# A change to a kernel

A Trainium2 kernel in raw Bass. Each change is traced through the code before it is run; then its result is given, and at the end why.

## The inputs

From the reference program:

~~~python
D_MODEL = 2048
BATCH = 1
SEQ = 256
DEPTH = 1
D_MIX = D_MODEL
D_LRU = D_MIX // 2
D_RET = D_MIX - D_LRU
LRU_BLOCKS = 8
LRU_BLOCK_W = D_LRU // LRU_BLOCKS
CONV_W = 4
LRU_C = 8.0
RET_HEADS = 8
RET_HD = D_RET // RET_HEADS
CHUNK = 128
ROPE_BASE = 10000.0
D_FF = ((8 * D_MODEL + 3 * 256 - 1) // (3 * 256)) * 256
EPS = 1e-6
SPLITS = (D_LRU, 2 * D_LRU, 2 * D_LRU + D_RET, 2 * D_LRU + 2 * D_RET, 2 * D_LRU + 3 * D_RET)
D_IN = 2 * D_LRU + 4 * D_RET
GRID_W = 64
CTX_LEN = 256
D_SGU = D_MODEL // 4
SGU_HEADS = 4
SGU_HD = D_SGU // SGU_HEADS
SGU_CHUNK = 128
D_MLSTM = D_MODEL // 2
MLSTM_HEADS = 4
MLSTM_HD = D_MLSTM // MLSTM_HEADS
MLSTM_CHUNK = 128
QK_CONV = 3
D_POOL = D_MODEL // 4
POOL_WINDOWS = (2, 4, 8, 16)
POOL_GC = D_POOL // len(POOL_WINDOWS)
N_GATES = 2 * 2 * MLSTM_HEADS
OFF_U = 0
OFF_V = OFF_U + D_SGU
OFF_P = OFF_V + D_SGU
OFF_Q = OFF_P + D_POOL
OFF_O = OFF_Q + D_MLSTM
OFF_K = OFF_O + D_MLSTM
OFF_VM = OFF_K + D_MLSTM
OFF_G = OFF_VM + D_MLSTM
def setup_inputs(seed=0):
    out = dict(first_inputs(seed))
    for name, value in second_inputs(seed + 1).items():
        if name != "x":
            out[name + "_2"] = value
    return out
def setup_inputs(seed=0):
    import zlib
    import numpy as np
    out = dict(_drawn_inputs(seed))
    spreads = {}
    factors = {'ln1_w': 2.794,
     'conv_b': 3.105,
     'gate_a_b': 64.0,
     'gate_x_b': 55.733,
     'ret_gn_w': 6.287,
     'ln2_w': 3.99,
     'final_norm_w': 2.784,
     'ctx_2': 4.078,
     'c_ctx_2': 4.571,
     'ada_b_2': 2.953,
     'norm_mix_2': 4.089,
     'norm_ffn_2': 18.908,
     'sgu_norm_2': 8.0,
     'sgu_b_2': 4.675,
     'mlstm_norm_2': 42.419,
     'pool_scale_2': 3.384,
     'qk_conv_2': 3.285}
    for name, (base, spread) in spreads.items():
        noise = np.random.default_rng([zlib.crc32(name.encode()), seed]).standard_normal(out[name].shape)
        drawn = base * np.exp(spread * noise) if base else spread * noise
        out[name] = __import__('jax').numpy.asarray(drawn.astype(out[name].dtype))
    for name, factor in factors.items():
        out[name] = (out[name] * factor).astype(out[name].dtype)
    return out
~~~

## The kernel

This version passes the check below. Parts that the changes do not touch are left out, as marked.

~~~python
from contextlib import ExitStack
import numpy as np
import concourse.bass as bass
from concourse import mybir
ALU = mybir.AluOpType
ACT = mybir.ActivationFunctionType
AX = mybir.AxisListType
F32 = mybir.dt.float32
F32R = mybir.dt.float32r
U32 = mybir.dt.uint32
I32 = mybir.dt.int32
P = 128
NB = 2
T = NB * P
D = 2048
KT = D // P
EPS = 1e-6
CW = 512
# ... lines 19 to 27 left out
W_IN_TILES = 6144 // CW
W_IN_HEAD = 2
D_FF = 5632
FT = D_FF // CW
# ... lines 32 to 36 left out
MH = 4
MD = 256
# ... lines 39 to 42 left out
W2_TILES = O_G // CW
W2_ORDER = (0, 1, 2, 3, 4, 7, 8, 9, 10, 5, 6)
W2_HEAD = 3
CTX_TILES = 2 * D_ML // CW
NG = 16
VA = MD + 1
NKEY = 128
PH = 8
TOPK = 16
SLOTS = PH * TOPK
GATH = 8
GROUPS = 4
GH = PH // GROUPS
GSTEP = SLOTS // GROUPS
# ... lines 57 to 62 stand in the diff
FF_LAST = "aad" * 4
S_IN = 0
S_OUT = S_IN + W_IN_TILES * CPT
S_FFN = S_OUT + OUT_TILES * CPT
S_STEP = S_FFN + len(FF_FIRST)
S_LAST = S_STEP + (FT - 1) * len(FF_STEP)
S_CTX = S_LAST + len(FF_LAST)
S_IN2 = S_CTX + CTX_TILES * CPT
S_OUT2 = S_IN2 + W2_TILES * CPT
S_WQ = S_OUT2 + OUT_TILES * CPT
NCH = S_WQ + OUT_TILES * CPT
Q_IN = 0
Q_OUT = Q_IN + W_IN_TILES
Q_FFN = Q_OUT + OUT_TILES
# ... lines 77 to 79 left out
Q_WQ = Q_OUT2 + OUT_TILES
COL, NCOL = {}, 0
for _name, _w in (("ln1", KT), ("ln2", KT), ("ba", LB), ("bx", LB), ("conv", CONV_W * LB), ("convb", LB), ("lam", LB),
                  ("gnw", HEADS), ("nmix", KT), ("nffn", KT), ("ada_b", 6 * KT), ("qkconv", 3 * 2 * MB), ("mlnorm", MB),
                  ("pscale", len(PW)), ("c", KT), ("cctx", KT), ("sgub", SH), ("bgate", 4), ("xi", HEADS),
                  ("zeta", HEADS), ("sel", 2), ("iota", TOPK)):
# ... lines 86 to 92 left out
def lin(const, i=None, step=0):
    return const if i is None else i * step + const
def build(nc, a, out):
    with ExitStack() as ctx:
        sems = {}
        def sem(name):
            if name not in sems:
                sems[name] = ctx.enter_context(nc.semaphore(name))
            return sems[name]
        class Chain:
            def __init__(self, eng, name):
                self.eng, self.sem, self.n = eng, sem(name), 0
            def mark(self, ins):
                self.n += 1
                ins.then_inc(self.sem, 1)
            def sync(self):
                self.eng.wait_ge(self.sem, self.n)
            def __call__(self, ins):
                self.mark(ins)
                self.sync()
        region, words = {}, 0
        for name, n in (("ident", P), ("cols", 512), ("modt", 12 * KT), ("small", 512), ("X", NB * D), ("UH", KT * T),
                        ("UL", KT * T), ("RAW", SLOTS_W * D), ("WH", SLOTS_W * D), ("P", 12288),
# ... lines 116 to 118 left out
        arena = ctx.enter_context(nc.sbuf_tensor("arena", [P, words], F32))
        arena_at = nc.lookup_mloc(arena).addr
        def view(name, where, off, shape, dt=F32):
            return nc.alloc_sbuf_tensor_at(name, [P] + shape, dt, offset=arena_at + 4 * (region[where] + off))
        ident = view("ident", "ident", 0, [P])
        cols = view("cols", "cols", 0, [512])
        modt = view("modt", "modt", 0, [6 * KT, 2])
        X = view("X", "X", 0, [NB, D])
        UH = view("UH", "UH", 0, [KT, T], F32R)
        UL = view("UL", "UL", 0, [KT, T], F32R)
# ... lines 129 to 135 stand in the diff
        small_at = [0]
        def tiny(name, shape, dt=F32):
            n = int(np.prod(shape))
            v = view(name, "small", small_at[0], shape, dt)
            small_at[0] += -(-n // 8) * 8
            assert small_at[0] <= 512
            return v
        def col(name, j=0, n=1, rows=P):
            o, w = COL[name]
            assert j + n <= w
            return cols[0:rows, o + j:o + j + n]
        ss = tiny("ss", [NB])
        ms = tiny("ms", [NB])
        rms = tiny("rms", [NB])
# ... lines 150 to 159 left out
        acc_free_act, acc_free_dve = sem("acc_free_act"), sem("acc_free_dve")
        Pin = view("Pin", "P", 0, [NB, 6144])
        XN = view("XN", "TMP", 0, [NB, D])
# ... lines 163 to 207 left out
        XN2 = view("XN2", "P", 0, [NB, D])
# ... lines 209 to 219 left out
        gb1 = view("gb1", "TMP", 0, [D])
        gb2 = view("gb2", "TMP", D, [D])
        g_tmp = view("g_tmp", "MISC", 0, [NB, CW])
        sc_row = view("sc_row", "P", 4096, [D])
        sh_row = view("sh_row", "P", 6144, [D])
        q_tok = view("q_tok", "P", 8192, [2, NB, CW])
        q_t = view("q_t", "P", 10240, [2, 2 * GH, T])
        key_s = [view("key_s0", "C", 0, [2 * PH, NKEY]), view("key_s1", "TMP", 0, [2 * PH, NKEY])]
        cand = view("cand", "C", 2048, [GH, TOPK, TOPK])
        hot = view("hot", "C", 2048 + GH * TOPK * TOPK, [GH, TOPK, TOPK])
        top_v = view("top_v", "MISC", 0, [2 * GH, TOPK])
        top_i = view("top_i", "MISC", 64, [2 * GH, TOPK], U32)
        top_f = view("top_f", "MISC", 128, [2 * GH, TOPK])
        best_v = view("best_v", "MISC", 192, [GH, TOPK])
        best_i = view("best_i", "MISC", 224, [GH, TOPK], U32)
        pick_i = view("pick_i", "MISC", 256, [GSTEP], U32)
        pick_f = view("pick_f", "MISC", 288, [GSTEP])
        exp_f = [view(f"exp_f{i}", "MISC", 320 + 32 * i, [GSTEP]) for i in range(2)]
        soft = view("soft", "TMP", 4096, [NB * PH])
        idx = view("idx", "TMP", 4096 + SLOTS, [NB, SLOTS], U32)
        gate_w = view("gate_w", "TMP", 4096 + SLOTS * 3, [NB, SLOTS])
# ... lines 241 to 247 stand in the diff
        n_ml = tiny("n_ml", [2, NB])
        dcy = tiny("dcy", [2, NB])
        co = tiny("co", [5, 2, NB, MH])
        den = tiny("den", [2])
        l_ms = [tiny(f"l_ms{i}", [NB * MH]) for i in range(3)]
        def lat_half(o):
            return lambda b: P2[:, b // 4, o + (b % 4) * T:o + (b % 4 + 1) * T]
        l_rows = [P2[0:MH, 0, 512 * i:512 * (i + 1)].rearrange("p (d t) -> p d t", d=2) for i in range(3)] + \
                 [P2[0:MH, 1, 512 * i:512 * (i + 1)].rearrange("p (d t) -> p d t", d=2) for i in range(3)]
# ... lines 257 to 277 left out
        norm_of = ((X, XN), (X, XN), (X, XN), (ctx_x, ctx_n), (X, XN2), (X, XN2))
# ... lines 279 to 286 left out
        def hdim(x):
            return x[:, :].unsqueeze(2)
        block = ctx.enter_context(nc.Block())
        @block.sync
        def _(sp):
            sp.dma_start(X[:, :, :], a["x"].rearrange("o (b p) d -> p (o b) d", p=P)).then_inc(sem("x_landed"), 16)
# ... lines 293 to 303 left out
            sp.dma_start(out.rearrange("o (b p) d -> p (o b) d", p=P), X[:, :, :]).then_inc(sem("out_stored"), 16)
            sp.wait_ge(sem("out_stored"), 16)
        @block.gpsimd
        def _(pool):
# ... lines 308 to 316 left out
            pool.dma_start(fnw[:, :], a["fnw"].partition_broadcast(P)).then_inc(sem("fnw_landed"), 16)
            pool.wait_ge(sem("x2_ready"), 1)
            pool.dma_start(ctx_x[:, :, :], a["ctx"].rearrange("o (b p) d -> p (o b) d", p=P)).then_inc(
                sem("ctx_landed"), 16)
            pool.wait_ge(sem("ctx_done"), 1)
            pool.dma_start(sgu_n[:, :], a["sgu_n"].partition_broadcast(P)).then_inc(sem("sgu_n_landed"), 16)
            for table, g0, b in (("u_tab", 0, 0), ("u_tab", SLOTS, 1), ("v_tab", 2 * SLOTS, 0), ("v_tab", 3 * SLOTS, 1)):
                with pool.Fori(0, GROUPS) as i:
                    if g0 < 2 * SLOTS:
                        pool.wait_ge(sem("idx_ready"), lin(b * GROUPS + 1, i, 1))
                        pool.sem_inc(sem("gathers"), 1)
                    for s in range(GSTEP):
                        if s % GATH == 0:
                            pool.tensor_copy(step_idx[:, s // GATH, :], idx[:, b, bass.ds(lin(s, i, GSTEP), GATH)]).then_inc(
                                sem("step_idx_ready"), 1)
                            pool.wait_ge(sem("step_idx_ready"), lin(g0 // GATH + s // GATH + 1, i, GSTEP // GATH))
                        pool.wait_ge(sem("row_used"), lin(g0 + s + 1, i, GSTEP))
                        pool.sem_inc(sem("gathers"), 1)
# ... lines 335 to 337 left out
                        ).then_inc(sem(f"row_landed{s % GATH}"), 16)
        @block.tensor
        def _(pe):
# ... lines 341 to 354 left out
            def tile(n, q, par, i=None, per=0, qper=0, work=iter(())):
                pe.wait_ge(acc_free_act, lin(q + 1, i, qper))
                pe.wait_ge(acc_free_dve, lin(q + 1, i, qper))
# ... lines 358 to 387 left out
            def lru():
                pe.wait_ge(acc_free_act, Q_IN + W_IN_HEAD + 2)
                pe.wait_ge(acc_free_dve, Q_IN + W_IN_HEAD + 2)
# ... lines 391 to 393 left out
                pe.wait_ge(acc_free_dve, Q_IN + 4 + 2)
# ... lines 395 to 411 left out
            pe.wait_ge(acc_free_dve, Q_OUT + 2)
# ... lines 413 to 448 left out
            def step(kinds, n, i=None, tile=0, down=0):
                m = dict.fromkeys(kinds, 0)
                for p, kind in enumerate(kinds):
                    at, k = n + p, m[kind]
                    m[kind] += 1
                    if k == 0 and kind in "gu":
                        q = Q_FFN + 2 * tile + "gu".index(kind)
                        pe.wait_ge(acc_free_act, lin(q + 1, i, 2))
                        pe.wait_ge(acc_free_dve, lin(q + 1, i, 2))
# ... lines 458 to 473 left out
                    else:
                        if k == 0:
                            pe.wait_ge(sem("ffT_ready"), lin(CK * (down + 1), i, CK))
                        pe.wait_ge(sem("down_added"), lin(2 + OUT_TILES * down + k - 1, i, OUT_TILES))
# ... lines 478 to 509 left out
            def gate_rows(s):
                pe.wait_ge(sem("g_row_ready"), s + 1)
                for typ in range(2):
                    for d in range(2):
                        g0 = (2 * d + typ) * MH
# ... lines 515 to 554 left out
            pe.wait_ge(sem("down_added"), 2 + FT * OUT_TILES)
            norm_turned(3, 2, ctx_n)
            u_ready(2)
            def context():
# ... lines 559 to 563 left out
                pe.wait_ge(acc_free_dve, Q_CTX + CTX_TILES // 2 + 2)
# ... lines 565 to 570 left out
            pe.wait_ge(acc_free_dve, Q_IN2 + 2)
# ... lines 572 to 581 left out
            def rows_kept(tiles):
                pe.wait_ge(acc_free_act, Q_IN2 + tiles + 2)
                pe.wait_ge(acc_free_dve, Q_IN2 + tiles + 2)
# ... lines 585 to 687 left out
            def queries():
                pe.wait_ge(sem("spread_ready"), 16)
                yield from pause(5)
                for t in range(OUT_TILES):
                    pe.wait_ge(acc_free_act, Q_WQ + t + 3)
                    pe.wait_ge(acc_free_dve, Q_WQ + t + 3)
# ... lines 694 to 696 left out
                    if t:
                        pe.wait_ge(sem("key_s_ready"), 2 * t)
# ... lines 699 to 706 left out
        def _(act):
            chain = Chain(act, "act_chain")
            def hi(n, i=None, per=0):
# ... lines 710 to 712 left out
                act.activation(WH[:, n % SLOTS_W, :], raw[:, n % SLOTS_W, :], ACT.Copy).then_inc(hi_ready, 1)
# ... lines 714 to 732 left out
            def to(dst, width):
                def evacuate(par, t):
                    act.activation(dst(t), ACC[par][0][:, 0:width], ACT.Copy).then_inc(acc_free_act, 1)
                return evacuate
            def nothing(par, t):
                act.sem_inc(acc_free_act, 1)
            def norm_rows(call):
                x, xn = norm_of[call]
                act.wait_ge(sem("norm_begins"), call + 1)
                act.activation(xn[:, 1, :], x[:, 1, :], ACT.Square, accum_out=ss[:, 1:2]).then_inc(sem("ss_ready"), 1)
                act.wait_ge(sem("ms_ready"), call + 1)
                act.activation(rms[:, :], ms[:, :], ACT.Sqrt).then_inc(sem("rms_ready"), 1)
                act.wait_ge(sem("rinv_ready"), call + 1)
                act.activation(xn[:, 1, :], x[:, 1, :], ACT.Copy, scale=rinv[:, 1:2]).then_inc(sem("xn_ready"), 1)
            def norm_turned(rows, call, scale, bias=None, normed=False):
                if not normed:
                    norm_rows(rows)
                for j in range(8):
                    act.wait_ge(sem("xn_turned"), 8 * call + j + 1)
                    for m in range(2):
                        k = 2 * j + m
                        src = ALLB[j][:, m * T:(m + 1) * T]
                        if bias is None:
                            ins = act.activation(UH[:, k, :], src, ACT.Copy, scale=scale(k))
                        else:
                            ins = act.activation(UH[:, k, :], src, ACT.Identity, scale=scale(k), bias=bias(k))
                        ins.then_inc(sem("uh_ready"), 1)
# ... lines 760 to 764 left out
            act.activation(lam_t[1][:, :], lam_t[0][:, :], ACT.Exp, scale=-1.0).then_inc(sem("lam_exp"), 1)
            for m in range(LEAD):
                hi(m)
            act.sem_inc(acc_free_act, 2)
# ... lines 769 to 771 left out
            def lru():
                yield
                for j in range(4):
                    act.wait_ge(sem("lru_x_turned"), j + 1)
                    act.activation(lru_x[:, 2 * j:2 * j + 2, CONV_W - 1:],
                                   DB[j][:, :].rearrange("p (b t) -> p b t", t=T), ACT.Copy).then_inc(sem("lru_x_ready"), 1)
                yield from pause(9)
                for j in range(4):
                    act.wait_ge(sem("lru_g_turned"), j + 1)
                    act.activation(lru_g[:, 2 * j:2 * j + 2, :], DB[j][:, :].rearrange("p (b t) -> p b t", t=T),
                                   ACT.Gelu_apprx_tanh).then_inc(sem("lru_g_ready"), 1)
# ... lines 783 to 799 left out
                for b in range(LB):
                    act.activation(rg(b), rg(b), ACT.Exp, scale=n_col[:, b:b + 1]).then_inc(sem("lru_a_ready"), 1)
# ... lines 802 to 805 left out
                act.activation(lru_b[:, :, :], lru_b[:, :, :], ACT.Sqrt).then_inc(sem("lru_root"), 1)
            linear_among(S_IN, Q_IN, W_IN_HEAD, W_IN_TILES, to_pin, lru())
            act.wait_ge(sem("lru_y_ready"), 1)
            act.activation(UH[:, 0:LB, :], lru_g[:, :, :], ACT.Copy).then_inc(sem("lru_yh_ready"), 1)
            for j in range(8):
                act.wait_ge(sem("qk_turned"), j + 1)
                qk = half(j // 4)
                for m in range(2):
                    ins = act.activation(qk(2 * (j % 4) + m), (DB if j < 4 else bank[0:4])[j % 4][:, m * T:(m + 1) * T],
                                         ACT.Copy)
                ins.then_inc(sem("qk_ready"), 1)
            act.wait_ge(sem("ret_kv"), 1)
            for j in range(2):
                act.activation(ret_r[:, 4 * j:4 * j + 4, :], DB[j][:, :].rearrange("p (h e) -> p h e", e=P),
                               ACT.Copy).then_inc(sem("ret_r_ready"), 1)
            act.activation(Pin[:, :, C_G:C_G + 1024], Pin[:, :, C_G:C_G + 1024], ACT.Silu).then_inc(sem("ret_gate"), 1)
            act.wait_ge(sem("gn_var"), 1)
            act.activation(gn[1][:, :], gn[0][:, :], ACT.Sqrt).then_inc(sem("gn_root"), 1)
# ... lines 824 to 830 left out
            act.activation(cond[:, :, 0:2], csil[:, :, :], ACT.Copy).then_inc(sem("cond_hi"), 1)
            norm_turned(1, 1, lambda k: col("ln2", k))
            def step(kinds, n, i=None, tile=0):
                m = dict.fromkeys(kinds, 0)
                for p, kind in enumerate(kinds):
                    hi(n + LEAD + p, i, len(FF_STEP))
                    m[kind] += 1
                    if kind == "g" and m[kind] == CPT:
# ... lines 839 to 841 left out
                        for b in range(NB):
                            ins = act.activation(ff_g[:, b, :], ACC[0][b][:, :], ACT.Silu)
                        ins.then_inc(acc_free_act, 2)
                    if kind == "a" and m[kind] % CPT == 0:
# ... lines 846 to 849 left out
                        act.activation(ada_rows[0:4, t, :], ACC[0][t][0:4, :], ACT.Copy).then_inc(sem("ada_rows_ready"), 1)
            def turned(i=None, nth=0):
                act.wait_ge(sem("ff_turned"), lin(nth + 1, i, 1))
                for k in range(CK):
                    act.activation(FH[:, k, :], bank[2 + k // 2][:, (k % 2) * T:(k % 2 + 1) * T], ACT.Copy).then_inc(
# ... lines 855 to 862 left out
            def pads(name, base, banks, pad, done):
                for j in range(4):
                    act.wait_ge(sem(name), base + j + 1)
                    act.activation(pad[:, 2 * j:2 * j + 2, 1:T + 1], banks[j][:, :].rearrange("p (b t) -> p b t", t=T),
                                   ACT.Copy).then_inc(sem(done), 1)
            def keys_turned(S, banks):
                pads("k_turned", 4 * S.s, banks, S.pad, "k_pad_ready")
            def keys_silu(S):
                act.wait_ge(sem("k_conv"), S.s + 1)
                for b in range(MB):
                    ins = act.activation(S.kT(b), S.kT(b), ACT.Silu)
                    if b == MB // 2 - 1:
                        yield
                ins.then_inc(sem("k_silu"), 1)
# ... lines 877 to 883 left out
            def gate_weights(s):
                act.wait_ge(sem("tables_landed"), 16 * 6)
                act.activation(wg_h[s][:, :, :], wg[:, :, :], ACT.Copy).then_inc(sem("wg_hi"), 1)
# ... lines 887 to 890 left out
            def gate_rows(S):
# ... lines 892 to 903 left out
                act.sem_inc(sem("rows_exp"), 1)
# ... lines 905 to 921 left out
            def to_p2(par, t):
                act.activation(P2[:, 0, W2_ORDER[t] * CW:(W2_ORDER[t] + 1) * CW], ACC[par][0][:, :], ACT.Copy).then_inc(
# ... lines 924 to 926 left out
            def mixers():
                act.wait_ge(acc_free_dve, Q_IN2 + W2_HEAD + 2)
                act.activation(P2[:, :, O_U:O_P], P2[:, :, O_U:O_P], ACT.Gelu_apprx_tanh).then_inc(sem("sgu_gelu"), 1)
                yield from pause(2)
                for g in range(len(PW)):
                    act.wait_ge(sem("pool_ps"), g // 2 * 2 + 2)
                    act.activation(pool_d[:, g, :], DB[g // 2][:, (g % 2) * T:(g % 2 + 1) * T], ACT.Copy).then_inc(
                        sem("pool_d_ready"), 1)
                act.wait_ge(sem("sgu_ms"), 1)
                act.activation(rms[:, :], ms[:, :], ACT.Sqrt).then_inc(sem("sgu_root"), 1)
# ... lines 937 to 942 left out
                for k in range(4):
                    act.wait_ge(sem("sgu_turned"), k // 2 + 1)
                    act.activation(sgu_t[:, k, :], DB[k // 2][:, (k % 2) * T:(k % 2 + 1) * T], ACT.Copy).then_inc(
# ... lines 946 to 957 left out
                for b in range(MB):
                    ins = act.activation(qT(b), qT(b), ACT.Silu)
                    if b == 3:
                        yield
                ins.then_inc(sem("q_silu"), 1)
# ... lines 963 to 969 left out
            for step, d, n in L.steps:
                def weights(h):
# ... lines 972 to 974 left out
                    act.activation(wb[:, h % 2, :], DB[h % 2][:, 0:P], ACT.Exp, bias=co[:, 0, d, n, h:h + 1]).then_inc(
# ... lines 976 to 987 left out
            for g in range(len(PW)):
                act.activation(UH[:, 12 + g, :], pool_y[:, g, :], ACT.Copy).then_inc(sem("yh2_ready"), 1)
            for k in range(4):
                act.activation(UH[:, k, :], sgu_t[:, k, :], ACT.Copy).then_inc(sem("yh2_ready"), 1)
            act.wait_ge(sem("ml_ms"), 1)
            act.activation(l_ms[1][:, :], l_ms[0][:, :], ACT.Sqrt).then_inc(sem("ml_root"), 1)
            for j in range(4):
                act.wait_ge(sem("ml_turned"), j + 1)
                for m in range(2):
                    b = 2 * j + m
                    act.activation(UH[:, 4 + b, :], DB[j][:, m * T:(m + 1) * T], ACT.Copy, scale=col("mlnorm", b)).then_inc(
                        sem("yh2_ready"), 1)
            def spread(q, dst):
                for j in range(4):
                    act.wait_ge(sem("spread_ps"), 4 * q + j + 1)
                    act.activation(dst[:, j * CW:(j + 1) * CW], DB[j][:, :], ACT.Copy).then_inc(sem("spread_ready"), 1)
            spread(0, gb1)
            spread(1, gb2)
            linear(S_OUT2, Q_OUT2, OUT_TILES, nothing)
# ... lines 1007 to 1010 left out
            def to_q(par, t):
                if t >= 2:
                    act.wait_ge(sem("pq_turned"), 2 * (t - 1))
                act.activation(q_tok[:, t % 2, 0, :], ACC[par][0][:, :], ACT.Copy).then_inc(acc_free_act, 1)
            def queries():
                yield from pause(6)
                for t in range(OUT_TILES):
                    for j in range(2):
                        act.wait_ge(sem("pq_turned"), 2 * t + j + 1)
                        act.activation(q_t[:, t % 2, 2 * j:2 * j + 2, :], DB[j][:, :].rearrange("p (b t) -> p b t", t=T),
                                       ACT.Copy).then_inc(sem("q_t_ready"), 1)
                    yield from pause(2)
                    for b in range(NB):
                        act.wait_ge(sem("key_ps"), NB * t + b + 1)
                        act.activation(key_s[b][:, 2 * GH * t:2 * GH * (t + 1), :],
                                       DB[2 + b][:, :].rearrange("p (b t) -> p b t", t=NKEY), ACT.Copy).then_inc(
# ... lines 1027 to 1040 stand in the diff
            def lo(n, i=None, per=0):
                if i is None and n >= NCH:
                    return
                dve.wait_ge(hi_ready, lin(n + 1, i, per))
                dve.tensor_tensor(WL[:, n % SLOTS_W, :], raw[:, n % SLOTS_W, :], WH[:, n % SLOTS_W, :].bitcast(F32),
                                  ALU.subtract).then_inc(lo_ready, 1)
            def tile(n, evacuate, i=None, per=0, work=iter(())):
                for m in range(CPT):
                    lo(n + LEAD + m, i, per)
                    next(work, None)
                dve.wait_ge(split_used, lin(n + CPT, i, per))
                evacuate()
            def linear(n0, q0, tiles, evacuate):
                pairs = tiles // 2
                last = n0 + tiles * CPT == NCH
                with dve.Fori(0, pairs - last) as i:
# ... lines 1057 to 1065 left out
            def to(dst, width):
                def evacuate(par, t):
                    dve.tensor_copy(dst(t), ACC[par][1][:, 0:width]).then_inc(acc_free_dve, 1)
                return evacuate
            def add_to_x(par, t):
                for b in range(NB):
                    x = X[:, b, bass.ds(t * CW, CW)]
                    ins = dve.tensor_tensor(x, ACC[par][b][:, :], x, ALU.add)
                ins.then_inc(acc_free_dve, 1)
            def norm_rows(call):
                x, xn = norm_of[call]
                dve.sem_inc(sem("norm_begins"), 1)
                link(dve.tensor_tensor_reduce(xn[:, 0, :], x[:, 0, :], x[:, 0, :], 1.0, 0.0, ALU.mult, ALU.add, ss[:, 0:1]))
                dve.wait_ge(sem("ss_ready"), call + 1)
                dve.tensor_scalar(ms[:, :], ss[:, :], 1.0 / D, EPS, ALU.mult, ALU.add).then_inc(sem("ms_ready"), 1)
                dve.wait_ge(sem("rms_ready"), call + 1)
                dve.reciprocal(rinv[:, :], rms[:, :]).then_inc(sem("rinv_ready"), 1)
                dve.wait_ge(sem("rinv_ready"), call + 1)
                dve.tensor_scalar(xn[:, 0, :], x[:, 0, :], rinv[:, 0:1], None, ALU.mult).then_inc(sem("xn_ready"), 1)
            def norm_turned(rows, call, scale, bias=None, normed=False):
                if not normed:
                    norm_rows(rows)
                for k in range(KT):
                    src = ALLB[k // 2][:, (k % 2) * T:(k % 2 + 1) * T]
                    dve.wait_ge(sem("uh_ready"), KT * call + k // 2 * 2 + 2)
                    if bias is None:
                        ins = dve.scalar_tensor_tensor(UL[:, k, :], src, scale(k), UH[:, k, :].bitcast(F32), ALU.mult,
                                                       ALU.subtract)
                    else:
                        link(dve.tensor_scalar(mod_tmp[:, k % 2, :], src, scale(k), bias(k), ALU.mult, ALU.add))
                        ins = dve.tensor_tensor(UL[:, k, :], mod_tmp[:, k % 2, :], UH[:, k, :].bitcast(F32), ALU.subtract)
                    ins.then_inc(sem("u_ready"), 1)
# ... lines 1098 to 1118 left out
            dve.sem_inc(acc_free_dve, 2)
# ... lines 1120 to 1123 left out
            def lru():
# ... lines 1125 to 1138 left out
                dve.sem_inc(sem("lru_u_ready"), 1)
# ... lines 1140 to 1165 left out
                dve.wait_ge(acc_free_dve, Q_IN + 8 + 2)
                dve.wait_ge(sem("lru_y_ready"), 1)
                for b in range(NB):
# ... lines 1169 to 1179 left out
                    dve.sem_inc(sem("rope_ready"), 1)
# ... lines 1181 to 1187 left out
            dve.tensor_tensor(ret_kz[:, :, :], Pin[:, 0, C_Q + 1024:C_V].rearrange("p (h e) -> p h e", e=P),
                              cols[:, o:o + HEADS].unsqueeze(2).to_broadcast([P, HEADS, P]), ALU.mult).then_inc(
                sem("ret_kz_ready"), 1)
            dve.wait_ge(sem("decay_landed"), 16)
            for j in range(4):
                dve.wait_ge(sem("ret_scores"), j + 1)
                for m in range(2):
                    h = 2 * j + m
                    ins = dve.tensor_tensor(ret_s[:, h, :, :], DB[j][:, m * T:(m + 1) * T].rearrange("p (n q) -> p n q", q=P),
                                            decay[:, h:h + 1, :].to_broadcast([P, NB, P]), ALU.mult)
                ins.then_inc(sem("ret_s_ready"), 1)
# ... lines 1199 to 1216 left out
            dve.tensor_scalar(gn[0][:, :], gn[0][:, :], 1.0 / P, EPS, ALU.mult, ALU.add).then_inc(sem("gn_var"), 1)
# ... lines 1218 to 1230 left out
            dve.wait_ge(acc_free_dve, Q_FFN + 2)
# ... lines 1232 to 1235 left out
            dve.sem_inc(sem("cond_ready"), 1)
            norm_turned(1, 1, lambda k: col("ln2", k))
            dve.sem_inc(sem("down_added"), 2)
            def up(i=None, nth=0):
# ... lines 1240 to 1242 left out
                for b in range(NB):
                    ins = dve.tensor_tensor(ff[:, b, :], ACC[1][b][:, :], ff_g[:, b, :], ALU.mult)
                ins.then_inc(sem("ff_ready"), 1)
                dve.sem_inc(acc_free_dve, 2)
# ... lines 1247 to 1251 left out
            def add_down(n, j, i=None, per=0):
                dve.wait_ge(split_used, lin(n + 1, i, per))
                for b in range(NB):
                    x = X[:, b, j * CW:(j + 1) * CW]
                    ins = dve.tensor_tensor(x, DB[2 * (j % 2) + b][:, :], x, ALU.add)
                ins.then_inc(sem("down_added"), 1)
# ... lines 1258 to 1283 left out
            dve.wait_ge(sem("down_added"), 2 + FT * OUT_TILES)
# ... lines 1285 to 1296 left out
            dve.sem_inc(sem("x2_ready"), 1)
# ... lines 1298 to 1316 left out
            def gate_rows(S):
# ... lines 1318 to 1323 left out
                dve.sem_inc(sem("gate_rows_kept"), 1)
# ... lines 1325 to 1348 left out
                dve.sem_inc(sem("row_max"), 1)
                if S.lat:
                    link(dve.tensor_scalar(S.b, S.M, -1.0, None, ALU.mult))
            def rows_done(S):
                dve.wait_ge(sem("rows_exp"), S.s + 1)
                dve.sem_inc(sem("rows_ready"), 1)
            def columns(S):
# ... lines 1356 to 1360 left out
                dve.sem_inc(sem("co_ready"), 1)
# ... lines 1362 to 1367 left out
            def updates(S, steps):
                u0 = upd[0]
                todo = [(d, n, h) for _, d, n in steps for h in range(MH)]
                def weigh(q):
                    if q < len(todo):
                        d, n, h = todo[q]
                        dve.tensor_scalar(vw[:, h % 2, :], S.v1[:, n, h, :], co[:, 1, d, n, h:h + 1], None, ALU.mult).then_inc(
                            sem("vw_ready"), 1)
# ... lines 1376 to 1379 left out
                for q, (d, n, h) in enumerate(todo):
# ... lines 1381 to 1383 left out
                    for kt in range(MKT):
                        s = st[:, d, h, kt, :]
                        ins = dve.scalar_tensor_tensor(s, s, co[:, 4, d, n, h:h + 1], ALLB[2 * h + kt][:, 0:VA], ALU.mult,
                                                       ALU.add)
                    ins.then_inc(sem("state_ready"), 1)
# ... lines 1389 to 1400 left out
            def context():
# ... lines 1402 to 1412 left out
                dve.sem_inc(sem("k_conv"), 1)
            linear_among(S_CTX, Q_CTX, 0, CTX_TILES, to_kv, context())
            dve.wait_ge(acc_free_act, Q_IN2 + 2)
            dve.wait_ge(acc_free_dve, Q_IN2 + 2)
# ... lines 1417 to 1422 left out
            dve.sem_inc(sem("ctx_done"), 1)
            norm_turned(4, 3, lambda k: sc_mix[:, 0, k:k + 1], lambda k: modt[:, k, 0:1], normed=True)
            gate_weights(1)
            def to_p2(par, t):
                dve.tensor_copy(P2[:, 1, W2_ORDER[t] * CW:(W2_ORDER[t] + 1) * CW], ACC[par][1][:, :]).then_inc(acc_free_dve, 1)
            linear(S_IN2, Q_IN2, W2_HEAD, to(lambda t: P2[:, 1, bass.ds(t * CW, CW)], CW))
            L = streams[1]
            def mixers():
# ... lines 1431 to 1437 left out
                dve.tensor_scalar(ms[:, :], ss[:, :], 1.0 / D_SGU, EPS, ALU.mult, ALU.add).then_inc(sem("sgu_ms"), 1)
# ... lines 1439 to 1441 left out
                for b in range(NB):
                    v = P2[:, b, O_V:O_P]
                    ins = dve.scalar_tensor_tensor(v, v, rinv[:, b:b + 1], sgu_n[:, :], ALU.mult, ALU.mult)
                ins.then_inc(sem("sgu_v_ready"), 1)
                yield from pause(2)
                dve.wait_ge(sem("sgu_ps"), 1)
                for n in range(NB):
                    for h in range(SH):
                        u = P2[:, n, O_U + h * P:O_U + (h + 1) * P]
                        ins = dve.scalar_tensor_tensor(u, DB[n][:, h * P:(h + 1) * P], col("sgub", h), u, ALU.add, ALU.mult)
                ins.then_inc(sem("sgu_y_ready"), 1)
# ... lines 1453 to 1461 left out
                dve.sem_inc(sem("q_conv"), 1)
                yield
                yield from conv(L, L.kT, MB, "k_pad_ready", 4)
                dve.sem_inc(sem("k_conv"), 1)
                yield from pause(3)
                dve.wait_ge(acc_free_act, Q_IN2 + 9 + 2)
                dve.wait_ge(acc_free_dve, Q_IN2 + 9 + 2)
                ones(L)
                dve.sem_inc(sem("v1_ready"), 1)
# ... lines 1471 to 1477 left out
                dve.sem_inc(sem("sc_t_ready"), 1)
# ... lines 1479 to 1482 left out
            for step, d, n in L.steps:
# ... lines 1484 to 1487 left out
                for h in range(MH):
# ... lines 1489 to 1497 left out
                    if step == 0:
                        ins = dve.tensor_scalar(y, t[:, 0:MD], den[:, 1:2], None, ALU.mult)
                    else:
                        ins = dve.scalar_tensor_tensor(y, t[:, 0:MD], den[:, 1:2], y, ALU.mult, ALU.add)
                    ins.then_inc(sem("h_ready"), 1)
# ... lines 1503 to 1512 left out
            dve.tensor_scalar(l_ms[0][:, :], l_ms[2][:, :], 1.0 / MD, EPS, ALU.mult, ALU.add).then_inc(sem("ml_ms"), 1)
# ... lines 1514 to 1521 left out
            dve.sem_inc(sem("ml_y_ready"), 1)
# ... lines 1523 to 1534 left out
            def add_gated(par, t):
                for b in range(NB):
                    ins = dve.tensor_tensor(g_tmp[:, b, :], ACC[par][b][:, :], gb1[:, bass.ds(t * CW, CW)], ALU.mult)
                ins.then_inc(sem("gated"), 1)
                dve.wait_ge(sem("gated"), t + 1)
                for b in range(NB):
                    x = X[:, b, bass.ds(t * CW, CW)]
                    ins = dve.tensor_tensor(x, g_tmp[:, b, :], x, ALU.add)
                ins.then_inc(acc_free_dve, 1)
            dve.wait_ge(sem("spread_ready"), 8)
            linear(S_OUT2, Q_OUT2, OUT_TILES, add_gated)
            dve.wait_ge(acc_free_dve, Q_WQ + 2)
            norm_turned(5, 4, lambda k: sc_ffn[:, k:k + 1], lambda k: modt[:, 3 * KT + k, 0:1])
            def to_q(par, t):
                if t >= 2:
                    dve.wait_ge(sem("pq_turned"), 2 * (t - 1))
                dve.tensor_copy(q_tok[:, t % 2, 1, :], ACC[par][1][:, :]).then_inc(acc_free_dve, 1)
            def top16(values, keep, pos):
                for r in range(2):
# ... lines 1554 to 1559 left out
                    if r == 0:
                        for v, k in zip(values, keep):
                            link.mark(dve.match_replace(v, k[:, w], v, LOWEST))
                    link.sync()
                    yield
            def choose(b, g):
                lists = range(2 * GH)
                dve.wait_ge(sem("key_s_ready"), NB * g + b + 1)
                yield from top16([key_s[b][:, 2 * GH * g + hp, :] for hp in lists], [top_v[:, hp, :] for hp in lists],
                                 [top_i[:, hp, :] for hp in lists])
                link.mark(dve.tensor_copy(top_f[:, :, :], top_i[:, :, :]))
                both = top_v[:, :, :].rearrange("p (h s) k -> p h s k", s=2)
                full = [P, GH, TOPK, TOPK]
                link(dve.tensor_tensor(cand[:, :, :, :], both[:, :, 0, :].unsqueeze(3).to_broadcast(full),
                                       both[:, :, 1, :].unsqueeze(2).to_broadcast(full), ALU.add))
# ... lines 1575 to 1580 left out
                for s in range(2):
                    op, by = (ALU.logical_shift_right, 4) if s == 0 else (ALU.bitwise_and, TOPK - 1)
                    link(dve.tensor_scalar(pick_i[:, :], ranks, by, None, op))
                    link(dve.tensor_copy(pick_f[:, :], pick_i[:, :]))
                    link(dve.tensor_tensor(hots, cols[:, o:o + TOPK].unsqueeze(1).to_broadcast([P, GSTEP, TOPK]),
                                           pick_f[:, :].unsqueeze(2).to_broadcast([P, GSTEP, TOPK]), ALU.is_equal))
                    link(dve.tensor_tensor(hot[:, :, :, :], hot[:, :, :, :], of[:, :, s, :].unsqueeze(2).to_broadcast(full),
                                           ALU.mult))
                    link(dve.tensor_reduce(exp_f[s][:, :], hots, AX.X, ALU.add))
                    yield
                link(dve.scalar_tensor_tensor(pick_f[:, :], exp_f[0][:, :], float(NKEY), exp_f[1][:, :], ALU.mult, ALU.add))
                mine = slice(GSTEP * g, GSTEP * (g + 1))
                dve.tensor_copy(idx[:, b, mine], pick_f[:, :]).then_inc(sem("idx_ready"), 1)
                w = gate_w[:, b, mine].rearrange("p (h k) -> p h k", k=TOPK)
                link(dve.tensor_tensor(w, best_v[:, :, :], best_v[:, :, 0:1].to_broadcast([P, GH, TOPK]), ALU.subtract))
            def choices(which):
                for b, g in which:
                    yield from choose(b, g)
            def early():
                dve.wait_ge(sem("spread_ready"), 16)
                for b in range(NB):
                    link(dve.tensor_tensor(XN2[:, b, :], XN2[:, b, :], sc_row[:, :], ALU.mult))
# ... lines 1603 to 1608 stand in the diff
            def landed(g0, s, i=None):
# ... lines 1610 to 1660 stand in the diff
                    sem("out_ready"), 1)
def tables():
    f = np.float32
    pos, half = np.arange(T, dtype=f), P // 2
    freq = (f(10000.0) ** (-np.arange(0, P, 2, dtype=f) / f(P))).astype(f)
    ang = pos[:, None] * freq[None, :]
    rope = np.stack([np.cos(ang), np.sin(ang)], 1).astype(f).reshape(NB, P, 2, half).transpose(1, 0, 2, 3)
    lg = np.log1p(-np.exp2(-5.0 - np.arange(HEADS, dtype=np.float64)))
    k = np.arange(P)
# ... lines 1670 to 1686 left out
    out = {"rope": rope, "decay": decay, "pool_t": pool, "mask": mask, "ident": np.eye(P), "xi": xi, "zeta": zeta, "sel": sel,
           "iota": np.tile(np.arange(TOPK), (P, 1))}
    return {n: np.ascontiguousarray(v, dtype=f) for n, v in out.items()}
def chunks(w, rows_first=False):
    k, n = w.shape
    c = w.reshape(k // (CK * P), CK, P, n // CW, CW)
    c = c.transpose(0, 3, 2, 1, 4) if rows_first else c.transpose(3, 0, 2, 1, 4)
    return c.reshape(c.shape[0], c.shape[1], P, CK * CW)
def layout(v):
# ... lines 1696 to 1698 left out
    stream = np.empty((NCH, P, CK * CW), np.float32)
# ... lines 1700 to 1756 left out
~~~

## The check

Each version is built for the chip and then run in the instruction-level simulator with its race detector on. The run must end, and the outputs must be finite and agree with the reference within bounds. A version can fail by a data race, a semaphore race, a deadlock, NaN or inf, wrong values, a read of memory that it has not written, or a refusal by the build. The simulator fills memory that was never written with NaN and refuses most reads of bytes that still belong to an earlier tile. The race detector takes semaphore waits and drains, with what follows from them, as order. Queue order serves between TensorE's matmuls and transposes, except in the row-tile case below; on another engine it does not order a compute instruction's write after an earlier compute instruction's read, whatever the distance. It also counts as data races, when nothing orders them, two engines on one PSUM bank and 32-partition quadrant, reads included; two matmuls from different row tiles of one tiling mode into one bank and quadrant; and two Pool instructions in which different Q7 cores both read or both write the same 16 partitions, the cores being counted from each operand's start partition. A wait on an engine's compute instruction covers its earlier compute instructions. Most reads of SBUF or PSUM bytes last written under another tensor's name are refused, padding included.

## Change 1, to the kernel above

~~~diff
--- before.py
+++ after.py
@@ -57,6 +57,7 @@
 LOWEST = -3.0e38
 ADA_TILES = 6 * D // CW
 ADA_STEP = 2
+NORMS = 6
 OUT_TILES = D // CW
 FF_FIRST = "gggg" + "uauauaua" + "aaaa"
 FF_STEP = "gggg" + "uauauaua" + "dadadaad"
@@ -129,7 +130,8 @@
         raw = view("raw", "RAW", 0, [SLOTS_W, CK * CW])
         WH = view("WH", "WH", 0, [SLOTS_W, CK * CW], F32R)
         WL = view("WL", "RAW", 0, [SLOTS_W, CK * CW], F32R)
-        bank = [ctx.enter_context(nc.psum_tensor(f"bank{i}", [P, CW], F32)) for i in range(8)]
+        psum = ctx.enter_context(nc.psum_tensor("bank", [P, 8, CW], F32))
+        bank = [psum[:, i, :] for i in range(8)]
         ACC = [bank[0:2], bank[2:4]]
         DB = bank[4:8]
         ALLB = DB + bank[0:4]
@@ -241,7 +243,9 @@
         dots = view("dots", "TMP", 4096 + SLOTS * 5, [NB, SLOTS])
         step_dots = view("step_dots", "TMP", 4096 + SLOTS * 7, [GSTEP])
         step_idx = view("step_idx", "TMP", 4096 + SLOTS * 8, [GSTEP // GATH, GATH], U32)
-        v_sum = view("v_sum", "P", 8192, [2, D])
+        gated_v = view("gated_v", "P", 0, [2, D])
+        xn_ps = [psum[:, 4 * b:4 * b + 4, :].rearrange("p a c -> p (a c)") for b in range(NB)]
+        v_ps = xn_ps
         nfin = view("nfin", "TMP", 0, [D])
         rows_g = view("rows_g", "RAW", 0, [GATH, D])
         m_st = tiny("m_st", [2, 2 * NB + 1])
@@ -1027,14 +1031,22 @@
                             sem("key_s_ready"), 1)
                     yield from pause(2)
             linear_among(S_WQ, Q_WQ, 0, OUT_TILES, to_q, queries())
-            act.wait_ge(sem("row_used"), GATH + SLOTS)
-            act.wait_ge(sem("dots_kept"), SLOTS // GSTEP)
-            act.activation(gate_w[:, :, :], gate_w[:, :, :], ACT.Exp).then_inc(sem("slots_ready"), 1)
-            act.activation(dots[:, :, :], dots[:, :, :], ACT.Gelu_apprx_tanh).then_inc(sem("slots_ready"), 1)
+            act.wait_ge(sem("xn2_ready"), 1)
+            act.wait_ge(acc_free_dve, Q_WQ + OUT_TILES + 2)
+            act.wait_ge(sem("key_s_ready"), NB * OUT_TILES)
+            for b in range(NB):
+                act.activation(xn_ps[b], XN2[:, b, :], ACT.Copy).then_inc(sem("xn_ps_ready"), 1)
             act.dma_start(nfin[:, :], a["nfin"].partition_broadcast(P)).then_inc(sem("nfin_landed"), 16)
             for b in range(NB):
-                act.wait_ge(sem("fin_ms"), b + 1)
-                act.activation(rms[:, b:b + 1], ms[:, b:b + 1], ACT.Sqrt).then_inc(sem("fin_root"), 1)
+                if b == 0:
+                    act.wait_ge(sem("row_used"), GATH + SLOTS)
+                else:
+                    act.wait_ge(sem("dots_kept"), SLOTS // GSTEP)
+                act.activation(gate_w[:, b, :], gate_w[:, b, :], ACT.Exp).then_inc(sem("slots_ready"), 1)
+                act.activation(dots[:, b, :], dots[:, b, :], ACT.Gelu_apprx_tanh).then_inc(sem("slots_ready"), 1)
+            for b in range(NB):
+                act.wait_ge(sem("ms_ready"), NORMS + b + 1)
+                act.activation(rms[:, b:b + 1], ms[:, b:b + 1], ACT.Sqrt).then_inc(sem("rms_ready"), 1)
         @block.vector
         def _(dve):
             link = Chain(dve, "dve_chain")
@@ -1603,6 +1615,7 @@
                     yield
                     link(dve.tensor_tensor(XN2[:, b, :], XN2[:, b, :], sh_row[:, :], ALU.add))
                     yield
+                dve.sem_inc(sem("xn2_ready"), 1)
                 yield from pause(5)
                 yield from choices(((0, 0), (0, 1)))
             linear_among(S_WQ, Q_WQ, 0, OUT_TILES, to_q, early())
@@ -1610,51 +1623,61 @@
                 dve.wait_ge(sem(f"row_landed{s % GATH}"), lin(16 * ((g0 + s) // GATH + 1), i, 16 * GSTEP // GATH))
             dve.sem_inc(sem("row_used"), GATH)
             pieces = choices([(0, g) for g in range(2, GROUPS)] + [(1, g) for g in range(GROUPS)])
+            dve.wait_ge(sem("xn_ps_ready"), 1)
             for s in range(SLOTS):
                 landed(0, s)
                 r = rows_g[:, s % GATH, :]
-                dve.tensor_tensor_reduce(r, r, XN2[:, 0, :], 1.0, 0.0, ALU.mult, ALU.add, dots[:, 0, s:s + 1]).then_inc(
+                dve.tensor_tensor_reduce(r, r, xn_ps[0], 1.0, 0.0, ALU.mult, ALU.add, dots[:, 0, s:s + 1]).then_inc(
                     sem("row_used"), 1)
                 if s % 3 == 2:
                     next(pieces, None)
             for _ in pieces:
                 pass
+            dve.wait_ge(sem("xn_ps_ready"), 2)
             with dve.Fori(0, SLOTS // GSTEP) as i:
                 for s in range(GSTEP):
                     landed(SLOTS, s, i)
                     r = rows_g[:, s % GATH, :]
-                    dve.tensor_tensor_reduce(r, r, XN2[:, 1, :], 1.0, 0.0, ALU.mult, ALU.add,
+                    dve.tensor_tensor_reduce(r, r, xn_ps[1], 1.0, 0.0, ALU.mult, ALU.add,
                                              step_dots[:, s:s + 1]).then_inc(sem("row_used"), 1)
                 dve.wait_ge(sem("row_used"), lin(GATH + SLOTS + GSTEP, i, GSTEP))
                 dve.tensor_copy(dots[:, 1, bass.ds(i * GSTEP, GSTEP)], step_dots[:, :]).then_inc(sem("dots_kept"), 1)
                 dve.wait_ge(sem("dots_kept"), lin(1, i, 1))
             dve.wait_ge(sem("dots_kept"), SLOTS // GSTEP)
-            dve.wait_ge(sem("slots_ready"), 1)
-            w = gate_w[:, :, :].rearrange("p b (h k) -> p (b h) k", k=TOPK)
-            link(dve.tensor_reduce(soft[:, :], w, AX.X, ALU.add))
-            link(dve.reciprocal(soft[:, :], soft[:, :]))
-            link(dve.tensor_tensor(w, w, soft[:, :].unsqueeze(2).to_broadcast([P, NB * PH, TOPK]), ALU.mult))
-            dve.wait_ge(sem("slots_ready"), 2)
-            link(dve.tensor_tensor(gate_w[:, :, :], gate_w[:, :, :], dots[:, :, :], ALU.mult))
+            def weigh(g0, s, b, i=None):
+                landed(g0, s, i)
+                dve.wait_ge(sem("row_used"), lin(GATH + g0 + s - 1, i, GSTEP))
+                w = gate_w[:, b, s:s + 1] if i is None else gate_w[:, b, bass.ds(lin(s, i, GSTEP), 1)]
+                r, v = rows_g[:, s % GATH, :], v_ps[s % 2]
+                if i is None and s < 2:
+                    ins = dve.tensor_scalar(v, r, w, None, ALU.mult)
+                else:
+                    ins = dve.scalar_tensor_tensor(v, r, w, v, ALU.mult, ALU.add)
+                ins.then_inc(sem("row_used"), 1)
             for b in range(NB):
+                dve.wait_ge(sem("slots_ready"), 2 * (b + 1))
+                w = gate_w[:, b, :].rearrange("p (h k) -> p h k", k=TOPK)
+                z = soft[:, b * PH:(b + 1) * PH]
+                link(dve.tensor_reduce(z, w, AX.X, ALU.add))
+                link(dve.reciprocal(z, z))
+                link(dve.tensor_tensor(w, w, z.unsqueeze(2).to_broadcast([P, PH, TOPK]), ALU.mult))
+                link(dve.tensor_tensor(gate_w[:, b, :], gate_w[:, b, :], dots[:, b, :], ALU.mult))
                 g0 = (NB + b) * SLOTS
-                link(dve.memset(v_sum[:, :, :], 0.0))
-                with dve.Fori(0, SLOTS // GSTEP) as i:
+                for s in range(GSTEP):
+                    weigh(g0, s, b)
+                with dve.Fori(1, SLOTS // GSTEP) as i:
                     for s in range(GSTEP):
-                        landed(g0, s, i)
-                        dve.wait_ge(sem("row_used"), lin(GATH + g0 + s - 1, i, GSTEP))
-                        v = v_sum[:, s % 2, :]
-                        dve.scalar_tensor_tensor(v, rows_g[:, s % GATH, :], gate_w[:, b, bass.ds(lin(s, i, GSTEP), 1)], v,
-                                                 ALU.mult, ALU.add).then_inc(sem("row_used"), 1)
+                        weigh(g0, s, b, i)
                 dve.wait_ge(sem("row_used"), GATH + g0 + SLOTS)
-                v = v_sum[:, 0, :]
-                link(dve.tensor_tensor(v, v, v_sum[:, 1, :], ALU.add))
-                link(dve.tensor_tensor(v, v, gb2[:, :], ALU.mult))
                 x = X[:, b, :]
-                link(dve.tensor_tensor(x, x, v, ALU.add))
-                link(dve.tensor_tensor_reduce(v_sum[:, 1, :], x, x, 1.0, 0.0, ALU.mult, ALU.add, ss[:, b:b + 1]))
-                dve.tensor_scalar(ms[:, b:b + 1], ss[:, b:b + 1], 1.0 / D, EPS, ALU.mult, ALU.add).then_inc(sem("fin_ms"), 1)
-                dve.wait_ge(sem("fin_root"), b + 1)
+                for j in range(2):
+                    link.mark(dve.tensor_tensor(gated_v[:, j, :], v_ps[j], gb2[:, :], ALU.mult))
+                link.sync()
+                for j in range(2):
+                    link(dve.tensor_tensor(x, x, gated_v[:, j, :], ALU.add))
+                link(dve.tensor_tensor_reduce(gated_v[:, 0, :], x, x, 1.0, 0.0, ALU.mult, ALU.add, ss[:, b:b + 1]))
+                dve.tensor_scalar(ms[:, b:b + 1], ss[:, b:b + 1], 1.0 / D, EPS, ALU.mult, ALU.add).then_inc(sem("ms_ready"), 1)
+                dve.wait_ge(sem("rms_ready"), NORMS + b + 1)
                 link(dve.reciprocal(rinv[:, b:b + 1], rms[:, b:b + 1]))
                 dve.wait_ge(sem("nfin_landed"), 16)
                 dve.scalar_tensor_tensor(x, x, rinv[:, b:b + 1], nfin[:, :], ALU.mult, ALU.mult).then_inc(
~~~

### Trace

1. Hunks in order.
- `NORMS = 6` is a new constant.
- `psum` replaces eight bank tensors with one `[P, 8, CW]` tensor; `bank[i]` become slices, so ACC is banks 0-3 and DB banks 4-7.
- `v_sum` (region P, word 8192) goes. `gated_v` takes P words 0-4095, the bytes of `XN2`. `xn_ps[0]` and `v_ps[0]` are banks 0-3; `xn_ps[1]` and `v_ps[1]` are banks 4-7.
- The act tail waits for `xn2_ready`, `acc_free_dve` and `key_s_ready`, copies XN2 into PSUM, starts the `nfin` DMA, then does Exp and Gelu per block, then Sqrt on `ms_ready`/`rms_ready`.
- `early()` gains `sem_inc(sem("xn2_ready"), 1)`.
- The dve tail reads XN2 from PSUM, accumulates v rows in PSUM with the first group unrolled, normalises the gates per block, and renames the final semaphores.

2. One PSUM tensor. Does a view need contiguous banks? `psum[:, 4*b:4*b+4, :].rearrange("p a c -> p (a c)")` gives 4 x 512 = 2048 fp32 along one partition, 8 KiB. Partitions come from dim 0, and the dtype is four bytes, as the Trainium skill's PSUM page asks of ScalarE and VectorE writes. The one-bank limit there concerns a matmul. Legal.

3. Operands of the new dve instructions. `tensor_tensor_reduce(r, r, xn_ps[0], ...)` takes one SBUF and one PSUM tensor. `scalar_tensor_tensor(v, r, w, v, ...)` has r in SBUF and v in PSUM, and w is a `[P, 1]` SBUF scalar. `tensor_tensor(gated_v[:, j, :], v_ps[j], gb2[:, :])` also has one PSUM input. The PSUM page's limit of one PSUM tensor input holds in each.

4. Are banks 0-7 quiet when act copies XN2? Act waits `acc_free_dve >= Q_WQ + OUT_TILES + 2`, which is every dve evacuation of ACC. Its own last reads of ACC and DB precede or are the `key_s_ready` copies, and it waits for NB * OUT_TILES = 8 of them. The matmuls those evacuations waited for come earlier still. XN2 itself is finished: each write in `early()` is inside `link(...)` before `xn2_ready`. Ordered.

5. Bank use in the dots phase. Dve starts on banks 0-3 after `xn_ps_ready >= 1`, while act may still write banks 4-7. The banks are disjoint. Dve touches 4-7 only after `xn_ps_ready >= 2`. No collision there.

6. Accumulation by hand, b=0, g0 = 256. At s=0 the wait is GATH+255; the `dots_kept` wait before it already covers all dot reads. `tensor_scalar` overwrites `v_ps[0]`. At s=1 the wait is GATH+256, and `v_ps[1]` is overwritten. At s=2 the wait is GATH+257, which means s=0 has completed, so the read of `v_ps[0]` is safe. In the loop, i=1, s=0: GATH+256-1+32 = GATH+287, which covers slot 30, the last writer of `v_ps[0]`. At i=3, s=31: GATH+286+96 = GATH+382, which covers slot 125, the same parity as 127. The row wait at i=1 is 16*(32+1)+64 = 592 = 16*37, right for the fifth trip of each row buffer in this block. The weight index is 32*i+s. All agree.

7. `gated_v` aliases XN2. Its first write follows `xn_ps_ready >= 2`, so act's XN2 reads are done. Both halves are written under the name `gated_v` before either is read, with `link.sync()` between. For b=1, `v_ps` is overwritten only after those synced reads. Clean.

8. Exp for b=0 after `row_used >= GATH + SLOTS`. Is `gate_w[:, 0, :]` complete then? The rows of slots 96-127 need `idx_ready >= 4`, which `choose(0, 3)` raises, so that piece must have been issued before the dots that consume those rows. The subtraction into `gate_w` follows the idx copy with no yield between. The last `row_used` increment therefore covers it. Block 1 of gate_w and dots is disjoint from what act touches, and its own Exp waits for `dots_kept` 4. Fine.

9. Norm counts. `norm_of` has six entries, so `ms_ready` and `rms_ready` stand at 6 before the tail. The waits at 7 and 8 match one increment per block.

10. The moved order around `act.dma_start(nfin[:, :], ...)`. Before the change, the waits `row_used >= GATH + SLOTS` and `dots_kept >= SLOTS // GSTEP` stood ahead of this DMA. Now both stand after it, and only the three waits of step 4 and the copies precede it. Whose bytes are they? `nfin = view("nfin", "TMP", 0, [D])` is TMP words 0-2047. `key_s1 = view("key_s1", "TMP", 0, [2 * PH, NKEY])` is 16 x 128 = 2048 words at TMP 0: exactly the same bytes.

11. Are the reads of `key_s[1]` finished by then? `early()` runs only `choices(((0, 0), (0, 1)))`, which use `key_s[0]`. The block-1 choices are in `pieces = choices([(0, g) for g in range(2, GROUPS)] + [(1, g) for g in range(GROUPS)])`, drawn one yield per three slots in the dots loop. That loop begins with `dve.wait_ge(sem("xn_ps_ready"), 1)`. So `choose(1, 0)` through `choose(1, 3)` read `key_s[1]`, and `match_replace` also writes into it, all after act's first copy.

12. Does anything make the DMA wait for them? `acc_free_dve >= Q_WQ + OUT_TILES + 2` is satisfied by the last `to_q`, ahead of every block-1 choice. `key_s_ready` and `xn2_ready` are earlier too. The other direction has no order either: dve waits for `nfin_landed` only at the very end. The DMA write and the block-1 reads and writes of the key scores are unordered.

13. What would the run show? Act issues the DMA right after two copies of about 2 µs each. Dve reaches `choose(1, 0)` only after the pieces for (0, 2) and (0, 3), dozens of gathered 1 MiB row sets later. The final-norm weights probably land first. The scores of block 1 are then replaced, and the same accesses could also be reported as bytes under another name, or as wrong expert picks. The root is the absent order.

14. Weighing. The PSUM moves, counts and aliases close. The `nfin` DMA over `key_s1` does not: no semaphore joins the two on any schedule. A data race is the forecast. A refusal to read bytes last written as `nfin` is the next likeliest report, and wrong values come behind it.

Verdict before the run: it fails with a data race (chance of passing: 4 in 100).

### Result

The version read memory that it had not written, or went out of bounds.

~~~text
RuntimeError: Attempt to read data for sbuf tensor key_s1_148 (id: 106) accessed memory that's potentially conflicting with
  - nfin_167 (line 123, 
~~~

## Trying a fix

Steps 10 to 12 found it. `nfin_167` is the DMA destination at TMP words 0-2047, and `key_s1_148` is the block-1 score view there, still read by `choose(1, g)`. The message is cut after "line 123". The repair must restore the `dots_kept` order before the DMA.

~~~diff
--- before.py
+++ after.py
@@ -1037,5 +1037,4 @@
             for b in range(NB):
                 act.activation(xn_ps[b], XN2[:, b, :], ACT.Copy).then_inc(sem("xn_ps_ready"), 1)
-            act.dma_start(nfin[:, :], a["nfin"].partition_broadcast(P)).then_inc(sem("nfin_landed"), 16)
             for b in range(NB):
                 if b == 0:
@@ -1045,4 +1044,5 @@
                 act.activation(gate_w[:, b, :], gate_w[:, b, :], ACT.Exp).then_inc(sem("slots_ready"), 1)
                 act.activation(dots[:, b, :], dots[:, b, :], ACT.Gelu_apprx_tanh).then_inc(sem("slots_ready"), 1)
+            act.dma_start(nfin[:, :], a["nfin"].partition_broadcast(P)).then_inc(sem("nfin_landed"), 16)
             for b in range(NB):
                 act.wait_ge(sem("ms_ready"), NORMS + b + 1)
~~~

The moved DMA follows act's wait for `dots_kept >= SLOTS // GSTEP`. Dve raises that count only after `for _ in pieces`, so every access to `key_s1` precedes the write. No count changes, and no wait cycle arises, since dve needs `nfin_landed` only after the weighted sums. The remaining risk is a fault hidden behind the first one, in the PSUM copies or the `gated_v` alias; their recount closes, so passing is likely. Chance of passing: 87 in 100.

The patched version passed the check.

The run confirms the move (the patched version was not run on a chip). It cures the fault and gives up only the early start of the `nfin` load. "The repair must restore the `dots_kept` order" is too strong: behind a wait for `idx_ready >= NB * GROUPS` would serve as well, since `choose(1, 3)` raises that count after its last use of the key scores. So would behind `row_used >= GATH + SLOTS`, if the first `top16` of `choose(1, 3)` falls within the loop's 42 `next` calls; some of the yields are left out.

## Why change 1 failed

The check's rule decides: most reads of SBUF or PSUM bytes last written under another tensor's name are refused, this one among them. Before the change the `row_used` and `dots_kept` waits both stood ahead of the DMA. Dve first raises `dots_kept` after `for _ in pieces` has drawn every block-1 choice, so the last read of the key scores preceded the load.

A chip would be harmed (not run): the overlap is physical, so block-1 expert choices would come from norm weights wherever the DMA lands before the key reads.

The trace in hindsight. Steps 10 to 12 reached the real cause. The wrong turn is step 14, which ranked "A data race is the forecast" above the refusal, although step 13 had already written "The final-norm weights probably land first" and named "bytes under another name" as a possible report.

The assumption left unchecked was that an absent order is reported as a race before the memory check speaks. The printed order puts the DMA after only two copies, while dve must first work through the pieces of `choose(0, 2)` and `choose(0, 3)`, drawn once per three slots. A late read after an early write fits the refusal directly, so the refusal was the better forecast.

The recounted numbers of step 6 (GATH+287, GATH+382, 592) hold, and the patched version passed with the counts and the `gated_v` alias of steps 6, 7 and 9 unchanged.

To carry over. When a DMA into a reused region is moved ahead of waits, list which views share its bytes and whether each of their reads and writes is still ordered before it; if the write likely lands first and the old view is then read, expect this checker to report a data race or, as here, to refuse the read under the other name.
